# A change to a kernel

A Trainium2 kernel in raw Bass. Each change is traced through the code before it is run; then its result is given, and at the end why.

## The inputs

From the reference program:

~~~python
D_MODEL = 1024
BATCH = 1
SEQ = 512
DEPTH = 2
CHUNK = 64
N_META = 16
EPS = 1e-6
NEG = -1e30
D_FF = 2816
MIX_A = D_MODEL // 2
CONV_W = 3
B_HEADS = 8
B_KV_HEADS = 2
B_GROUP = B_HEADS // B_KV_HEADS
B_HEAD_DIM = 64
WINDOW = 128
WINDOW_CHUNKS = WINDOW // CHUNK
N_BUCKETS = 32
MAX_DIST = 128
POOL_WIDTH = D_MODEL // 2
POOL_GROUPS = 4
POOL_GROUP_DIM = POOL_WIDTH // POOL_GROUPS
POOL_WINDOWS = (2, 4, 8, 16)
M_HEADS = 4
M_HEAD_DIM = 128
M_WIDTH = M_HEADS * M_HEAD_DIM
N_EVEN = (DEPTH + 1) // 2
N_ODD = DEPTH // 2
EV_IN = 3 * MIX_A + B_HEADS * B_HEAD_DIM + 2 * B_KV_HEADS * B_HEAD_DIM
EV_CAT = MIX_A + B_HEADS * B_HEAD_DIM
OD_IN = POOL_WIDTH + 4 * M_WIDTH + 2 * M_HEADS
OD_CAT = POOL_WIDTH + M_WIDTH
kernel_name = 'hybrid_conv_swa_pool_mlstm_macaron'
_drawn_inputs = setup_inputs
def setup_inputs(seed: int = 0) -> dict:
    key = jax.random.key(seed)
    ks = jax.random.split(key, 17)
    f32 = jnp.float32
    def nrm(k, shape, s):
        return jax.random.normal(k, shape, f32) * s
    x = nrm(ks[0], (BATCH, SEQ, D_MODEL), 1.0)
    meta_tokens = nrm(ks[1], (N_META, D_MODEL), 1.0)
    rel_bias = nrm(ks[2], (N_BUCKETS, B_HEADS), 0.3)
    norm_gains = 1.0 + nrm(ks[3], (DEPTH, 3, D_MODEL), 0.02)
    final_norm = 1.0 + nrm(ks[4], (D_MODEL,), 0.02)
    ffn_w_gate = nrm(ks[5], (DEPTH, 2, D_MODEL, D_FF), D_MODEL ** -0.5)
    ffn_w_up = nrm(ks[6], (DEPTH, 2, D_MODEL, D_FF), D_MODEL ** -0.5)
    ffn_w_down = nrm(ks[7], (DEPTH, 2, D_FF, D_MODEL), D_FF ** -0.5)
    ev_w_in = nrm(ks[8], (N_EVEN, D_MODEL, EV_IN), D_MODEL ** -0.5)
    ev_conv_w = nrm(ks[9], (N_EVEN, CONV_W, MIX_A), CONV_W ** -0.5)
    ev_sinks = nrm(ks[10], (N_EVEN, B_HEADS), 0.5)
    ev_w_out = nrm(ks[11], (N_EVEN, EV_CAT, D_MODEL), EV_CAT ** -0.5)
    od_w_in = nrm(ks[12], (N_ODD, D_MODEL, OD_IN), D_MODEL ** -0.5)
    f_bias = jnp.broadcast_to(jnp.linspace(3.0, 6.0, M_HEADS, dtype=f32), (N_ODD, M_HEADS))
    od_b_gates = jnp.concatenate([jnp.zeros((N_ODD, M_HEADS), f32), f_bias], axis=-1) \
        + nrm(ks[13], (N_ODD, 2 * M_HEADS), 0.1)
    od_pool_w = nrm(ks[14], (N_ODD, POOL_GROUPS, POOL_GROUP_DIM, POOL_GROUP_DIM), POOL_GROUP_DIM ** -0.5)
    od_pool_scale = 0.5 + nrm(ks[15], (N_ODD, POOL_WIDTH), 0.05)
    od_w_out = nrm(ks[16], (N_ODD, OD_CAT, D_MODEL), OD_CAT ** -0.5)
    return {'x': x, 'meta_tokens': meta_tokens, 'rel_bias': rel_bias, 'norm_gains': norm_gains,
            'final_norm': final_norm, 'ffn_w_gate': ffn_w_gate, 'ffn_w_up': ffn_w_up, 'ffn_w_down': ffn_w_down,
            'ev_w_in': ev_w_in, 'ev_conv_w': ev_conv_w, 'ev_sinks': ev_sinks, 'ev_w_out': ev_w_out,
            'od_w_in': od_w_in, 'od_b_gates': od_b_gates, 'od_pool_w': od_pool_w,
            'od_pool_scale': od_pool_scale, 'od_w_out': od_w_out}
def setup_inputs(seed=0):
    import zlib
    import numpy as np
    out = dict(_drawn_inputs(seed))
    spreads = {}
    factors = {'final_norm': 2.871, 'ev_sinks': 8.0, 'od_pool_scale': 3.196}
    for name, (base, spread) in spreads.items():
        noise = np.random.default_rng([zlib.crc32(name.encode()), seed]).standard_normal(out[name].shape)
        drawn = base * np.exp(spread * noise) if base else spread * noise
        out[name] = __import__('jax').numpy.asarray(drawn.astype(out[name].dtype))
    for name, factor in factors.items():
        out[name] = (out[name] * factor).astype(out[name].dtype)
    return out
~~~

## The kernel

This version passes the check below. Parts that the changes do not touch are left out, as marked.

~~~python
import concourse.bass as bass
from concourse import mybir
from contextlib import ExitStack
F32 = mybir.dt.float32
F32R = mybir.dt.float32r
ALU = mybir.AluOpType
ACT = mybir.ActivationFunctionType
AX = mybir.AxisListType
P = 128
D_MODEL = 1024
D_FF = 2816
N_META = 16
# ... lines 13 to 16 left out
KT = D_MODEL // P
FT = D_FF // P
HALF = L // 2
BACK = 256
FRONT = L - BACK
# ... lines 22 to 125 left out
ENDS = ((N_META, N_META + BACK), (N_META + BACK, L))
# ... lines 127 to 135 left out
def trunk(nc, x_dram, gains, w_gu, w_dn, ev_in, ev_out, od_in, od_out, conv_w, sinks, rel_bias, gate_b, pool_w,
          pool_scale, ident_in, onehot_in, causal_in, sel_in, out):
    table_dram = nc.dram_tensor("bias_table", [P, 8, TABLE], F32, kind="Internal").ap()
    with ExitStack() as ctx:
# ... lines 140 to 152 left out
        rms = sb("rms", [P, L])
        gate = sb("gate", [P, L])
        ss = sb("ss", [P, L])
# ... lines 156 to 160 left out
        up = sb("up", [P, L])
# ... lines 162 to 168 left out
        ones = sb("ones", [P, P])
        ident = sb("ident", [P, P])
# ... lines 171 to 176 left out
        eps_sb = sb("eps_sb", [P, 1])
# ... lines 178 to 255 left out
        gates, f_abs, gates_low = sq, ss, up
        pool_u, pool_d = gate, (up[:, :], spare[:, 2, 0:L])
        o_sig, y_mem = ss, sq
        psum = ctx.enter_context(nc.psum_tensor("psum", [P, 8, 512], F32))
# ... lines 260 to 271 left out
        stat_done, root_ready, rms_ready = sem("stat_done"), sem("root_ready"), sem("rms_ready")
        silu_ready, hh_ready, hl_ready = sem("silu_ready"), sem("hh_ready"), sem("hl_ready")
        end_done, end_x, x_gained = sem("end_done"), sem("end_x"), sem("x_gained")
        out_ready, final_pool, rms_copied = sem("out_ready"), sem("final_pool"), sem("rms_copied")
# ... lines 276 to 279 left out
        probs_ready, pt_done, pt_ready = sem("probs_ready"), sem("pt_done"), sem("pt_ready")
        pv_done, at_h, at_l = sem("pv_done"), sem("at_h"), sem("at_l")
        z_ready, conv_ready, cv_h, cv_l = sem("z_ready"), sem("conv_ready"), sem("cv_h"), sem("cv_l")
        gates_ready, softplus_ready, rows_ready, rowexp_ready = sem("gates_ready"), sem("softplus_ready"), sem("rows_ready"), sem("rowexp_ready")
        cols_done, cols_ready = sem("cols_done"), sem("cols_ready")
        rows_zero, rows_high, rows_low, sel_ready = sem("rows_zero"), sem("rows_high"), sem("rows_low"), sem("sel_ready")
        tok_done, tok_ready, kw_ready = sem("tok_done"), sem("tok_ready"), sem("kw_ready")
        spread_done, darg_ready, decay_ready, qw_ready = sem("spread_done"), sem("darg_ready"), sem("decay_ready"), sem("qw_ready")
        h_turned, v_ones, vmeta_ready, kv_done = sem("h_turned"), sem("v_ones"), sem("vmeta_ready"), sem("kv_done")
        sd_ready, state_ready, num_done, outcome, h_ready = sem("sd_ready"), sem("state_ready"), sem("num_done"), sem("outcome"), sem("h_ready")
        pool_ready, pool_done, po_h, po_l = sem("pool_ready"), sem("pool_done"), sem("po_h"), sem("po_l")
        sig_ready, yd_ready, yd_h, yd_l = sem("sig_ready"), sem("yd_ready"), sem("yd_h"), sem("yd_l")
        a11_high, s3_high, s2_high = sem("a11_high"), sem("s3_high"), sem("s2_high")
        s1_high, s4_high, a22_high = sem("s1_high"), sem("s4_high"), sem("a22_high")
        s3_sum, s1_sum, s2_sum, s4_sum = sem("s3_sum"), sem("s1_sum"), sem("s2_sum"), sem("s4_sum")
        a11_low, s3_low, s2_low = sem("a11_low"), sem("s3_low"), sem("s2_low")
        s1_low, s4_low, a22_low = sem("s1_low"), sem("s4_low"), sem("a22_low")
        p1_done, p2_done, p3_done, p4_done = sem("p1_done"), sem("p2_done"), sem("p3_done"), sem("p4_done")
        p5_done, p6_done, p7_done = sem("p5_done"), sem("p6_done"), sem("p7_done")
        p1_copied, u_copied, p7_out, u_out = sem("p1_copied"), sem("u_copied"), sem("p7_out"), sem("u_out")
        c22_out, a_out, c21_out, b_scaled, b_up = sem("c22_out"), sem("a_out"), sem("c21_out"), sem("b_scaled"), sem("b_up")
        silu_a, silu_b, high_a, high_b = sem("silu_a"), sem("silu_b"), sem("high_a"), sem("high_b")
        xg_ready, t1_ready, t2_ready, t_ready = sem("xg_ready"), sem("t1_ready"), sem("t2_ready"), sem("t_ready")
        first_high, others_high, t1_negative = sem("first_high"), sem("others_high"), sem("t1_negative")
        form_ready, first_ready, u_added = sem("form_ready"), sem("first_ready"), sem("u_added")
        down_front, down_back, down_scaled = sem("down_front"), sem("down_back"), sem("down_scaled")
        table_kept = sem("table_kept")
        a12_split, b21_split = sem("a12_split"), sem("b21_split")
# ... lines 308 to 313 stand in the diff
            return (ap2d[:, N_META:L] if real else ap2d[:, 0:L]).rearrange("p (h t) -> p h t", h=2)
        def width(real):
            return BACK if real else HALF
        def std_product(f):
            return up2 if f == STD_F - 1 else up[:, :]
        def acc(slot, real=False):
            return psum[:, 2 * slot, 0:SEQ] if real else psum[:, 2 * slot:2 * slot + 2, 0:HALF]
        def parts(slot, real=False):
            if real:
                return [(psum[:, 2 * slot, 0:SEQ], slice(N_META, L))]
            return [(psum[:, 2 * slot + j, 0:HALF], slice(HALF * j, HALF * (j + 1))) for j in range(2)]
        def front(slot):
            return psum[:, 2 * slot, 0:FRONT]
        def back(slot, part):
            return psum[:, 2 * slot + 1, BACK * part:BACK * (part + 1)]
        def f32(ap):
            return ap.bitcast(F32)
        def ss_part(part):
            return ss_parts[:, part, :]
        def gain(v, m):
            return g_sb[:, bass.ds(KT * v + m, 1)]
        def a12_in(g):
            return first_12 if leads(g) else high_12
        def raw_quarter(kind, g):
            return raw[:, raw_slot(kind, g), :]
        def real_from(name):
            return name == "od_out" or name[:4] == "ffn3"
        def store(queue, first, count, a, b):
# ... lines 342 to 344 left out
        def _(sp):
# ... lines 346 to 398 left out
            for dst, src in ((ident[:, :], ident_in), (sink_sb[:, :], sinks), (conv_sb[:, :], conv_w),
# ... lines 400 to 443 left out
            a, b = ENDS[0]
            sp.wait_ge(out_ready, 4)
# ... lines 446 to 448 left out
            sp.wait_ge(out_ready, 6)
            store(sp, 6, 2, a, b)
            a, b = ENDS[1]
            for first, count, ready in ((0, 2, 2), (2, 2, 4), (6, 2, 6)):
                sp.wait_ge(out_ready, 6 + ready)
# ... lines 454 to 456 left out
        def _(act):
# ... lines 458 to 473 left out
            def warm(function):
# ... lines 475 to 477 left out
                act.activation(root_warm[:, at:at + 1], ones[:, 0:1], function)
# ... lines 479 to 533 left out
            def split_x(v, m, to):
                act.activation(to[:, m, 0, :], x[:, m, :], ACT.Copy, scale=gain(v, m)).then_inc(xh_ready, 1)
            def gained(v, m, real):
                at = B11 if m < 4 else B21
                act.activation(ff[:, at:at + 2, m % 4, 0:width(real)], halves(x[:, m, :], real), ACT.Copy,
                               scale=gain(v, m)).then_inc(xg_ready, 1)
            def first_forms(q, j, real):
# ... lines 541 to 543 left out
                act.activation(ff[:, T2, j, 0:w], ff[:, T1, j, 0:w], ACT.Copy, scale=-1.0).then_inc(t1_negative, 1)
# ... lines 545 to 555 left out
            def high_sum(v):
                act.wait_ge(ss_ready, KT * (v + 1))
                act.activation(ss_part(0), ss[:, :], ACT.Copy).then_inc(ss_high, 1)
            def root(v, real=False):
                act.wait_ge(stat_done, v + 1)
                act.activation(two(rms[:, :], real), acc(3, real), ACT.Sqrt, scale=1.0 / D_MODEL,
                               bias=eps_sb[:, 0:1]).then_inc(root_ready, 1)
            def pair_root(v, real):
                act.wait_ge(stat_done, v + 1)
                for h in range(2):
                    last = act.activation(halves(rms, real)[:, h, :], psum[:, 4 * h + 3, 0:width(real)], ACT.Sqrt,
                                          scale=1.0 / D_MODEL, bias=eps_sb[:, 0:1])
                last.then_inc(root_ready, 1)
# ... lines 569 to 579 left out
            def p7_copy(n, real):
                to = halves((up2 if n % 2 else gate2), real)[:, 1, :]
                act.wait_ge(p7_done, n + 1)
                act.activation(to, psum[:, 4 * (n % 2) + 3, 0:width(real)], ACT.Copy, scale=-1.0).then_inc(p7_out, 1)
            def u_negative(n, real):
                to = halves((up2 if n % 2 else gate2), real)[:, 0, :]
                act.wait_ge(p6_done, n + 1)
                act.activation(to, psum[:, 4 * (n % 2) + 2, 0:width(real)], ACT.Copy, scale=-1.0).then_inc(u_out, 1)
            def hidden_high(g, real, b):
# ... lines 589 to 593 left out
                else:
                    act.wait_ge(a_out, 2 * g + 2)
                    act.activation(hs[:, k, 0, lo:L], up[:, lo:L], ACT.Copy).then_inc(high_a, 1)
            def groups(q, p):
# ... lines 598 to 601 left out
                for g in range(first, end):
# ... lines 603 to 647 left out
                    act.activation(gate[:, lo:L], gate[:, lo:L], ACT.Silu).then_inc(silu_a, 1)
# ... lines 649 to 669 left out
            def down(q, p):
# ... lines 671 to 676 left out
                if last:
                    warm(ACT.Sqrt)
                for i in range(KT):
# ... lines 680 to 683 left out
                    if x_next and i == 7:
                        warm(ACT.Sqrt)
                    if not real:
                        act.wait_ge(chunk_done, n + 2 * i + 2)
                        act.wait_ge(acc_free, t + i)
                        act.activation(spare[:, 2, 0:BACK], back(i % 4, 1), ACT.Copy).then_inc(down_back, 1)
# ... lines 690 to 697 left out
                    elif last and i < KT - 1:
# ... lines 699 to 701 left out
                        act.activation(xm, xm, ACT.Copy, scale=gain(6, i)).then_inc(x_gained, 1)
# ... lines 703 to 722 left out
            def out_tiles(name, q):
                n, t, g, real = CHUNK[name], TILE[name], GROUP[q, 0][0], real_from(name)
                for i in range(KT):
                    if i == 7:
                        warm(ACT.Sqrt)
# ... lines 728 to 760 left out
            warm(ACT.Sqrt)
            act.wait_ge(ss_zero, 1)
            for m in range(KT):
                if m >= 2:
                    act.wait_ge(ss_ready, m - 1)
                act.activation((sq, up)[m % 2][:, :], x[:, m, :], ACT.Square).then_inc(sq_ready, 1)
            high_sum(0)
            act.activation(sq[0:8, 0:TABLE], table[:, :], ACT.Copy).then_inc(table_kept, 1)
            def std_silu(f):
                act.wait_ge(acc_free, 2 * f + 1)
                act.activation(gate[:, :], gate[:, :], ACT.Silu).then_inc(silu_ready, 1)
# ... lines 772 to 831 left out
            def exponents(i):
# ... lines 833 to 836 left out
                for e in range(nh):
                    row_p = probs[0:nq, i % 3, e * nk:(e + 1) * nk]
                    act.activation(row_p, row_p, ACT.Exp, bias=top[0:nq, i % 3, e:e + 1],
# ... lines 840 to 879 left out
            for s in range(OD_TILES):
                next_high(CHUNK["od_in"] + s)
                if s == 1:
# ... lines 883 to 887 left out
                    act.activation(f, f, ACT.Exp, scale=-1.0).then_inc(act_step, 1)
                    act.wait_ge(act_step, 2)
                    act.activation(f, f, ACT.Ln, bias=1.0).then_inc(softplus_ready, 1)
                if s == 5:
                    act.wait_ge(rows_ready, 1)
                    for c in range(MC):
                        t0 = N_META + P * c
                        last = act.activation(r_w[:, t0:t0 + P], r_m[:, t0:t0 + P], ACT.Exp, scale=-1.0,
                                              bias=m_prev[:, c + 1:c + 2])
                        if c < MC - 1:
                            act.activation(r_ws[:, t0:t0 + P], r_a[:, t0:t0 + P], ACT.Exp, bias=neg_end[:, c + 1:c + 2])
                    act.activation(r_ws[:, 0:N_META], r_a[:, 0:N_META], ACT.Exp, bias=neg_end[:, 0:1])
                    last.then_inc(act_step, 1)
                    act.activation(r_b[:, N_META:L], r_b[:, N_META:L], ACT.Exp, scale=-1.0).then_inc(rowexp_ready, 1)
                    act.wait_ge(rows_zero, 1)
                    act.activation(row_parts[0:MH, 0, :], r_m[:, N_META:L], ACT.Copy, scale=-1.0)
# ... lines 904 to 914 left out
                    act.activation(v_tok[:, 0:4, 0:P], psum[:, 7, :].rearrange("p (c d) -> p c d", c=4), ACT.Copy).then_inc(tok_ready, 1)
                if s in D_SLOT:
                    h = D_SLOT.index(s)
                    act.wait_ge(h_turned, h + 1)
                    act.activation(h_mem[:, h, :], psum[:, 4, :], ACT.Copy).then_inc(outcome, 1)
                if s in A2_SLOT:
                    h = A2_SLOT.index(s)
                    act.wait_ge(spread_done, h + 1)
                    act.activation(v_tok[0:N_META, 4, 0:P], psum[0:N_META, 7, 0:P], ACT.Copy).then_inc(vmeta_ready, 1)
                    act.wait_ge(darg_ready, h + 1)
                    act.activation(decay[:, :, :], decay[:, :, :], ACT.Exp).then_inc(decay_ready, 1)
                if s in POOL_SLOT:
                    g = POOL_SLOT.index(s)
                    act.wait_ge(pool_done, g + 1)
                    act.activation(hs[:, g, 0, N_META:L], psum[:, POOL_BANK[g], :], ACT.Copy,
                                   scale=pools_sb[:, g:g + 1]).then_inc(po_h, 1)
                if s >= 17:
                    h = s - 17
                    act.wait_ge(acc_free, TILE["od_in"] + s + 1)
                    act.activation(o_sig[:, N_META:L], o_sig[:, N_META:L], ACT.Sigmoid).then_inc(sig_ready, 1)
                    act.wait_ge(yd_ready, h + 1)
                    act.activation(hs[:, 4 + h, 0, N_META:L], y_mem[:, N_META:L], ACT.Copy).then_inc(yd_h, 1)
            out_tiles("od_out", 3)
            groups(3, 0)
            down(3, 0)
            groups(3, 1)
            down(3, 1)
            for h, (a, b) in enumerate(ENDS):
# ... lines 943 to 952 stand in the diff
        def _(pool):
            steps = [0]
            def link(ins):
                steps[0] += 1
                ins.then_inc(pool_step, 1)
                pool.wait_ge(pool_step, steps[0])
            def clear_ss(v):
                if v:
                    pool.wait_ge(stat_done, v)
                pool.memset(ss[:, :], 0.0).then_inc(ss_zero, 1)
                pool.wait_ge(ss_zero, v + 1)
            clear_ss(0)
            clear_ss(1)
            pool.memset(zbuf[:, 0:2], 0.0).then_inc(pool_step, 1)
            steps[0] += 1
            pool.wait_ge(pool_step, steps[0])
            for s in range(EV_TILES):
                if s == 4:
                    pool.wait_ge(acc_free, TILE["ev_in"] + 5)
                    for b in range(1, 4):
                        t0 = N_META + HD * (2 * b - 1)
                        pool.tensor_copy(k_band[:, b - 1, 0:N_META], kT[:, 0:N_META])
                        last = pool.tensor_copy(k_band[:, b - 1, N_META:KEYS], kT[:, t0:t0 + 3 * HD])
                    last.then_inc(band_ready, 1)
                if s == 5:
                    pool.wait_ge(acc_free, TILE["ev_in"] + 6)
                    for b in range(1, 4):
                        t0 = N_META + HD * (2 * b - 1)
# ... lines 981 to 990 left out
            for s in range(OD_TILES):
                if s == 0:
                    pool.wait_ge(chunk_done, CHUNK["od_in"])
                    pool.memset(v_tok[:, :, P:P + 1], 1.0).then_inc(v_ones, 1)
                    pool.memset(f32(row_parts[:, :, :]), 0.0).then_inc(rows_zero, 1)
                if s in A2_SLOT:
                    h = A2_SLOT.index(s)
                    pool.wait_ge(cols_ready, 3)
                    pool.wait_ge(tok_ready, 3 * h + 2)
                    for c in range(3):
                        pool.tensor_scalar(k_w[:, c, :], k_tok[:, c, :], cols[:, 4 + c, h:h + 1], None, ALU.mult)
                    pool.tensor_scalar(k_w[0:N_META, 3, :], k_tok[0:N_META, 3, :], cols[0:N_META, 7, h:h + 1],
                                       None, ALU.mult).then_inc(kw_ready, 1)
                if OD_ORDER[s][0] == "p":
                    g = OD_ORDER[s][1]
                    w = POOL_WINDOWS[g]
                    pool.wait_ge(acc_free, TILE["od_in"] + s + 1)
                    src, lo = pool_u[:, :], 1
                    for r in range(g + 1):
                        dst = spare[:, r % 2, 0:L]
                        link(pool.tensor_tensor(dst[:, lo:L], src[:, lo:L], src[:, lo - (1 << r):L - (1 << r)], ALU.add))
                        src, lo = dst, lo + (2 << r)
                    if g >= 2:
                        pool.wait_ge(pool_done, g - 1)
                    d = pool_d[g % 2]
                    link(pool.tensor_scalar(d[:, N_META:L], src[:, N_META:L], 1.0 / w, None, ALU.mult))
                    pool.tensor_tensor(d[:, N_META:L], d[:, N_META:L], pool_u[:, N_META:L],
                                       ALU.subtract).then_inc(pool_ready, 1)
            pool.wait_ge(yd_l, 4)
            clear_ss(5)
# ... lines 1021 to 1027 stand in the diff
        def _(dve):
            steps = [0]
            def link(ins):
                steps[0] += 1
                ins.then_inc(dve_step, 1)
                dve.wait_ge(dve_step, steps[0])
            def low(n):
                slot = n % RING
                dve.wait_ge(wh_ready, n + 1)
                w = chunk_cols(n)
                dve.tensor_tensor(wl[:, slot, 0:w], raw[:, slot, 0:w], f32(wh[:, slot, 0:w]), ALU.subtract).then_inc(wl_ready, 1)
            def low_gates(n):
                slot = n % RING
                dve.wait_ge(wh_ready, n + 1)
                beside = wh[:, slot, :].rearrange("p (k c) -> p k c", k=KT)
                source = raw[:, slot, :].rearrange("p (k c) -> p k c", k=KT)
                dve.tensor_tensor(beside[:, :, 64:100], source[:, :, 0:36], f32(beside[:, :, 0:36]),
                                  ALU.subtract).then_inc(wl_ready, 1)
            def next_low(n):
                if n + RING == CHUNK["od_in"]:
                    low_gates(n + RING)
                elif n + RING < CHUNKS:
                    low(n + RING)
            def low_a11(g):
                dve.wait_ge(a11_high, g + 1)
                dve.tensor_tensor(wl[:, 4, :], raw_quarter("a11", g), f32(wh[:, 4, :]), ALU.subtract).then_inc(a11_low, 1)
            def sum_s3(g):
                dve.wait_ge(raw_in[raw_slot("a11", g)], RAW_COUNT["a11", g])
# ... lines 1056 to 1119 left out
            def add_square(v, i, real=False):
                lo = N_META if real else 0
                dve.wait_ge(sq_ready, i + (KT * v + 1))
                dve.tensor_tensor(ss[:, lo:L], ss[:, lo:L], sq[:, lo:L], ALU.add).then_inc(ss_ready, 1)
                dve.wait_ge(ss_ready, i + (KT * v + 1))
            def low_sum(v):
                dve.wait_ge(ss_high, SPLIT[v] + 1)
                dve.tensor_tensor(ss_part(1), ss[:, :], f32(ss_part(0)), ALU.subtract).then_inc(ss_low, 1)
# ... lines 1128 to 1166 left out
            def norm(v, real=False):
                dve.wait_ge(root_ready, v + 1)
                lo = N_META if real else 0
                dve.reciprocal(rms[:, lo:L], rms[:, lo:L]).then_inc(rms_ready, 1)
                dve.wait_ge(rms_ready, v + 1)
            def scaled(dst, slot, real=False):
                return dve.tensor_tensor(dst, acc(slot, real), two(rms[:, :], real), ALU.mult)
# ... lines 1174 to 1178 left out
            def down_residual(m, slot):
                downs[0] += 1
                dve.scalar_tensor_tensor(out=gate[:, 0:FRONT], in0=front(slot), scalar=0.5, in1=rms[:, 0:FRONT],
                                         op0=ALU.mult, op1=ALU.mult)
                dve.wait_ge(down_back, downs[0])
                dve.tensor_tensor(gate[:, FRONT:L], back(slot, 0), spare[:, 2, 0:BACK], ALU.add).then_inc(down_front, 1)
                dve.wait_ge(down_front, downs[0])
                dve.scalar_tensor_tensor(out=gate[:, FRONT:L], in0=gate[:, FRONT:L], scalar=0.5, in1=rms[:, FRONT:L],
                                         op0=ALU.mult, op1=ALU.mult).then_inc(down_scaled, 1)
                dve.wait_ge(down_scaled, downs[0])
                return dve.tensor_tensor(x[:, m, :], x[:, m, :], gate[:, :], ALU.add)
            def real_residual(m, slot):
                downs[0] += 1
                dve.scalar_tensor_tensor(out=gate[:, N_META:L], in0=acc(slot, True), scalar=0.5, in1=rms[:, N_META:L],
                                         op0=ALU.mult, op1=ALU.mult).then_inc(down_scaled, 1)
                dve.wait_ge(down_scaled, downs[0])
                return dve.tensor_tensor(x[:, m, N_META:L], x[:, m, N_META:L], gate[:, N_META:L], ALU.add)
            def rows_a(base, real):
                return psum[:, base:base + 2, 0:width(real)]
            def c22(n, real):
# ... lines 1199 to 1201 left out
                if leads(g):
                    u = halves((up2 if n % 2 else gate2), real)[:, 0, :]
                    bank = psum[:, 4 * (n % 2) + 1, 0:width(real)]
# ... lines 1205 to 1207 left out
                    dve.tensor_tensor(bank, bank, u, ALU.subtract).then_inc(u_added, 1)
# ... lines 1209 to 1217 left out
            def gate_a_out(g, real):
                dve.wait_ge(p3_done, 2 * g + 1)
                dve.tensor_tensor(halves(gate, real), rows_a(0, real), halves(rms, real), ALU.mult).then_inc(a_out, 1)
            def up_a_out(g, real):
                dve.wait_ge(p3_done, 2 * g + 2)
                dve.wait_ge(silu_a, g + 1)
                dve.tensor_tensor(halves(up, real), rows_a(4, real), halves(gate, real), ALU.mult).then_inc(a_out, 1)
            def gate_b_scale(g, real):
                lo = N_META if real else 0
                dve.wait_ge(c21_out, 2 * g + 1)
                dve.tensor_tensor(gate2[:, lo:L], gate2[:, lo:L], rms[:, lo:L], ALU.mult).then_inc(b_scaled, 1)
# ... lines 1229 to 1233 left out
            def hidden_low(g, real, b):
# ... lines 1235 to 1239 left out
                else:
                    dve.wait_ge(high_a, g + 1)
                    source = up
# ... lines 1243 to 1391 left out
            def std_gate(f):
                dve.wait_ge(chunk_done, 2 * f + 1)
                scaled(two(gate[:, :]), 2 * f % 4).then_inc(acc_free, 1)
            def std_up(f):
                dve.wait_ge(chunk_done, 2 * f + 2)
                dve.wait_ge(silu_ready, f + 1)
                dve.tensor_tensor(two(std_product(f)), acc((2 * f + 1) % 4), two(gate[:, :]), ALU.mult).then_inc(acc_free, 1)
# ... lines 1399 to 1401 left out
            dve.memset(eps_sb[:, :], EPS)
            dve.memset(ones[:, :], 1.0).then_inc(ones_set, 1)
            dve.wait_ge(ones_set, 1)
            dve.tensor_copy(ones_r[:, :], ones[:, :]).then_inc(ones_set, 1)
# ... lines 1406 to 1417 left out
            for m in range(KT):
                dve.wait_ge(sq_ready, m + 1)
                dve.tensor_tensor(ss[:, :], ss[:, :], (sq, up)[m % 2][:, :], ALU.add).then_inc(ss_ready, 1)
# ... lines 1421 to 1478 left out
            def softmax_scores(i):
# ... lines 1480 to 1482 left out
                if b is not None:
                    scores = psum[:, 4:6, :].rearrange("p b (h k) -> p (b h) k", h=2)[:, :, 0:nk]
                    bias = (bias_0 if b == 0 else bias_n)[:, 4 * hh_i:4 * hh_i + 4, :]
# ... lines 1486 to 1498 left out
                else:
                    dve.scalar_tensor_tensor(out=pr, in0=scores, scalar=HD ** -0.5, in1=bias, op0=ALU.mult,
                                             op1=ALU.add).then_inc(s_used, 1)
                dve.wait_ge(s_used, i + 1)
                link(dve.tensor_reduce(tp, pr, AX.X, ALU.max))
                link(dve.tensor_tensor(tp, tp, sk, ALU.max))
                link(dve.tensor_scalar(tp, tp, -1.0, None, ALU.mult))
                dve.tensor_tensor(sink_e[0:nq, i % 3, 0:nh], sk, tp, ALU.add).then_inc(top_ready, 1)
            def softmax_probs(i):
# ... lines 1508 to 1512 left out
                link(dve.tensor_tensor(tt, tt, sink_e[0:nq, i % 3, 0:nh], ALU.add))
                link(dve.reciprocal(tt, tt))
# ... lines 1515 to 1528 left out
            def conv_taps(j):
                dve.wait_ge(z_ready, j + 1)
                y = conv_x[:, :]
                link(dve.tensor_scalar(y, zbuf[:, 0:L], conv_sb[:, 3 * j:3 * j + 1], None, ALU.mult))
                for tap in (1, 2):
                    link(dve.scalar_tensor_tensor(out=y, in0=zbuf[:, tap:tap + L], scalar=conv_sb[:, 3 * j + tap:3 * j + tap + 1],
# ... lines 1535 to 1544 left out
            for s in range(EV_TILES):
# ... lines 1546 to 1560 left out
                if s == 4:
                    dve.wait_ge(bias_in, 48)
                    for e in range(8):
                        dve.tensor_scalar(bias_n[:, e, 0:N_META], ones[:, 0:N_META], rb_far[:, e:e + 1], None, ALU.mult)
                    dve.memset(bias_n[0:HD, :, KEYS - HD:KEYS], NEG)
                    dve.memset(bias_n[HD:P, :, N_META:N_META + HD], NEG)
                    link(dve.memset(bias_0[0:HD, :, N_META + HD:N_META + P], NEG))
# ... lines 1568 to 1579 left out
            def gate_biases():
                link(dve.scalar_tensor_tensor(out=gates[0:36, :], in0=gates[0:36, :], scalar=gateb_sb[0:36, 0:1],
                                              in1=gates_low[0:36, :], op0=ALU.add, op1=ALU.add))
                dve.tensor_scalar(m_prev[:, 0:1], ones[0:MH, 0:1], 0.0, None, ALU.mult).then_inc(gates_ready, 1)
            gate_spans = [(0, N_META)] + [(N_META + P * c, P) for c in range(MC)]
            def forget_sums():
                dve.wait_ge(softplus_ready, 1)
                link(dve.scalar_tensor_tensor(out=r_m[:, :], in0=gates[32:36, :], scalar=0.0, in1=f_abs[32:36, :],
                                              op0=ALU.min, op1=ALU.subtract))
                for t0, w in gate_spans:
                    last = dve.tensor_tensor_scan(r_b[:, t0:t0 + w], ones[0:MH, 0:w], r_m[:, t0:t0 + w], 0.0, ALU.mult, ALU.add)
                link(last)
                link(dve.tensor_tensor(r_a, gates[0:MH, :], r_b[:, :], ALU.subtract))
            def running_max(first, end_span):
                for c in range(first, end_span):
                    t0, w = gate_spans[c]
                    link(dve.tensor_tensor_scan(r_m[:, t0:t0 + w], r_a[:, t0:t0 + w], r_a[:, t0:t0 + w],
# ... lines 1597 to 1599 left out
                    link(dve.tensor_tensor(m_prev[:, c + 1:c + 2], r_b[:, end:end + 1], r_m[:, end:end + 1], ALU.add))
# ... lines 1601 to 1613 left out
            def scores_and_states(h):
# ... lines 1615 to 1620 left out
                kv = [psum[:, bank, at:at + P + 1] for bank in (6, 7) for at in (0, 256)]
                link(dve.tensor_copy(state[:, 0, :], kv[0]))
                for c in range(1, MC):
                    ins = dve.scalar_tensor_tensor(out=state[:, c, :], in0=state[:, c - 1, :], scalar=dec[:, c - 1:c],
                                                   in1=kv[c], op0=ALU.mult, op1=ALU.add)
                    if c < MC - 1:
                        link(ins)
                ins.then_inc(state_ready, 1)
            def memory_out(h):
                dve.wait_ge(outcome, 2 * h + 1)
                link(dve.tensor_tensor(den[:, :], den[:, :], cols[:, 8:8 + MC, h], ALU.max))
                link(dve.reciprocal(den[:, :], den[:, :]))
# ... lines 1633 to 1638 left out
            for s in range(OD_TILES):
# ... lines 1640 to 1643 left out
                if s == 0:
                    dve.tensor_tensor(two(gates_low[0:36, :]), psum[64:100, 2 * slot:2 * slot + 2, 0:HALF],
                                      two(rms[64:100, :]), ALU.mult)
                    dve.tensor_tensor(two(gates[0:36, :]), psum[0:36, 2 * slot:2 * slot + 2, 0:HALF], two(rms[0:36, :]),
                                      ALU.mult).then_inc(acc_free, 1)
                    dve.wait_ge(acc_free, t + 1)
                elif kind in "kvq":
                    if g >= 2:
                        dve.wait_ge(kv_done, g - 1)
                    if kind == "q":
                        dve.tensor_tensor(mqT[:, g % 2, :], acc(slot, True), rms[:, N_META:L], ALU.mult).then_inc(acc_free, 1)
# ... lines 1655 to 1691 left out
                if s in B_SLOT:
                    scores_and_states(B_SLOT.index(s))
                if s in POOL_SLOT:
                    g = POOL_SLOT.index(s)
                    dve.wait_ge(po_h, g + 1)
                    dve.scalar_tensor_tensor(out=hs[:, g, 1, N_META:L], in0=psum[:, POOL_BANK[g], :], scalar=pools_sb[:, g:g + 1],
                                             in1=f32(hs[:, g, 0, N_META:L]), op0=ALU.mult, op1=ALU.subtract).then_inc(po_l, 1)
                if s >= 17:
                    h = s - 17
                    dve.wait_ge(sig_ready, h + 1)
                    dve.wait_ge(outcome, 2 * h + 2)
                    dve.tensor_tensor(y_mem[:, N_META:L], o_sig[:, N_META:L], h_mem[:, h, :], ALU.mult).then_inc(yd_ready, 1)
                    dve.wait_ge(yd_h, h + 1)
                    dve.tensor_tensor(hs[:, 4 + h, 1, N_META:L], y_mem[:, N_META:L], f32(hs[:, 4 + h, 0, N_META:L]),
                                      ALU.subtract).then_inc(yd_l, 1)
            out_tiles("od_out", 3)
            groups(3, 0)
            down(3, 0)
            groups(3, 1)
            down(3, 1)
            def last_residual(h):
                a, b = ENDS[h]
                dve.wait_ge(end_done, h + 1)
                downs[0] += 1
                dve.scalar_tensor_tensor(out=gate[:, a:b], in0=psum[:, 6 + h, 0:BACK], scalar=0.5, in1=rms[:, a:b],
                                         op0=ALU.mult, op1=ALU.mult).then_inc(down_scaled, 1)
                dve.wait_ge(down_scaled, downs[0])
                dve.tensor_tensor(x[:, KT - 1, a:b], x[:, KT - 1, a:b], gate[:, a:b], ALU.add).then_inc(end_x, 1)
# ... lines 1720 to 1730 stand in the diff
                a, b = ENDS[h]
                dve.wait_ge(rms_copied, h + 1)
                dve.wait_ge(end_x, h + 1)
                dve.tensor_tensor(x[:, 6, a:b], x[:, 6, a:b], psum[:, 2 + h, 0:BACK], ALU.mult).then_inc(out_ready, 1)
                dve.scalar_tensor_tensor(out=x[:, 7, a:b], in0=x[:, 7, a:b], scalar=gain(6, 7), in1=psum[:, 2 + h, 0:BACK],
                                         op0=ALU.mult, op1=ALU.mult).then_inc(out_ready, 1)
            last_residual(0)
            dve.wait_ge(up_squares, 1)
            dve.tensor_tensor(ss[:, ENDS[0][0]:ENDS[0][1]], ss[:, ENDS[0][0]:ENDS[0][1]], up[:, ENDS[0][0]:ENDS[0][1]],
                              ALU.add).then_inc(ss_ready, 1)
            last_norm(0)
            last_residual(1)
            last_tiles(0)
            last_norm(1)
            last_tiles(1)
        @block.tensor
        def _(pe):
            def passes(outs, slot, col, both, k, start, stop, beside=False, at=None):
                w = slice(col * P, (col + 1) * P)
                at = k if at is None else at
                steps = ((wh, 0), (wh, 1)) if beside else ((wh, 0), (wh, 1), (wl, 0))
                for p, (weights, part) in enumerate(steps):
                    for dst, tok in outs:
                        last = pe.matmul(dst, weights[:, slot, w], both[:, at, part, tok],
                                         start=start and p == 0, stop=stop and p == len(steps) - 1)
                return last
            def ffn_passes(acc_at, slot, col, both, k, start, stop):
                w = slice(col * P, (col + 1) * P)
# ... lines 1759 to 1784 left out
            def sums(v, slot, real=False):
# ... lines 1786 to 1790 left out
                last.then_inc(stat_done, 1)
# ... lines 1792 to 1794 left out
            def pair_sums(v, real):
# ... lines 1796 to 1799 left out
                lo, w = (N_META, BACK) if real else (0, HALF)
                for h in range(2):
                    last = pe.matmul(psum[:, 4 * h + 3, 0:w], ones[:, :], ss[:, lo + w * h:lo + w * (h + 1)], start=True, stop=True)
                last.then_inc(stat_done, 1)
            def product(weights, slot, s, x_form, bank, start, real, q=None):
                w = width(real)
                for j in range(4):
# ... lines 1807 to 1810 left out
                    pe.matmul(psum[:, bank, 0:w], wh[:, slot, cols], high_x, start=start and j == 0, stop=False,
                              skip_group_check=True)
                    pe.matmul(psum[:, bank, 0:w], wh[:, slot, cols], low_x, start=False, stop=False, skip_group_check=True)
                    last = pe.matmul(psum[:, bank, 0:w], wl[:, slot, cols], high_x, start=False, stop=j == 3,
# ... lines 1815 to 1830 left out
            def p7(n, real, q=None):
# ... lines 1832 to 1835 left out
                if leads(g) and PASS_OF[g][1] == 0 and PASS_OF[g][0]:
                    pe.wait_ge(root_ready, V_FFN[PASS_OF[g][0]] + 1)
# ... lines 1838 to 1987 left out
            for _ in range(10):
                pe.matmul(psum[:, 7, 0:P], ones[:, :], ones[:, :], start=True, stop=True)
            for c in range(2 * STD_F):
                free(c)
                if c == 3:
                    pe.wait_ge(root_ready, 1)
# ... lines 1994 to 1999 left out
            def v_transposes():
                pe.wait_ge(acc_free, TILE["ev_in"] + 6)
                pe.wait_ge(far_ready, 1)
                for b in range(4):
                    t0 = N_META + P * b
                    pe.transpose(psum[:, 6, P * b:P * (b + 1)], vT[:, t0:t0 + P], ident[:, :])
                for b in range(3):
                    pe.transpose(psum[0:80, 7, P * b:P * (b + 1)], far_src[:, b, :], ident[:, :])
                pe.transpose(psum[0:N_META, 7, 3 * P:4 * P], vT[:, 0:N_META], ident[:, :]).then_inc(vt_done, 1)
# ... lines 2009 to 2031 left out
            def transpose_probs(i):
# ... lines 2033 to 2038 left out
                if b is None:
                    for e in range(8):
                        last = pe.transpose(psum[0:N_META, 7, N_META * e:N_META * (e + 1)],
                                            probs[0:N_META, i % 3, N_META * e:N_META * (e + 1)], ident[0:N_META, 0:N_META])
# ... lines 2043 to 2046 left out
                for e in range(4):
                    pr = probs[:, i % 3, e * nk:(e + 1) * nk]
                    pe.transpose(psum[0:far, 7, P * e:P * (e + 1)], pr[:, 0:far], ident[:, :])
                    last = pe.transpose(psum[:, 6, P * e:P * (e + 1)], pr[:, far:nk], ident[:, :])
# ... lines 2051 to 2076 left out
            for s in range(EV_TILES):
                t = TILE["ev_in"] + s
                free(t)
                if s == 3:
                    pe.wait_ge(root_ready, 2)
# ... lines 2082 to 2102 left out
            def turn_columns():
                pe.wait_ge(rowexp_ready, 1)
                pe.wait_ge(acc_free, TILE["od_in"] + 4)
                for c in range(MC):
                    t0 = N_META + P * c
                    pe.transpose(psum[:, 5, MH * c:MH * (c + 1)], r_a[:, t0:t0 + P], ident[0:MH, 0:MH])
                    if c < 3:
                        pe.transpose(psum[:, 5, MH * (4 + c):MH * (5 + c)], r_ws[:, t0:t0 + P], ident[0:MH, 0:MH])
                    pe.transpose(psum[:, 5, MH * (8 + c):MH * (9 + c)], r_b[:, t0:t0 + P], ident[0:MH, 0:MH])
                pe.transpose(psum[0:N_META, 5, MH * 7:MH * 8], r_ws[:, 0:N_META], ident[0:MH, 0:MH]).then_inc(cols_done, 1)
            def token_major(h):
# ... lines 2114 to 2122 left out
                for c in range(3):
                    t0 = N_META + P * c
                    pe.transpose(psum[:, 4, P * c:P * (c + 1)], mkT[:, j, t0:t0 + P], ident[:, :])
                pe.transpose(psum[0:N_META, 4, 3 * P:4 * P], mkT[:, j, 0:N_META], ident[:, :])
                for c in range(4):
                    t0 = N_META + P * c
                    last = pe.transpose(psum[:, 7, P * c:P * (c + 1)], mvT[:, j, t0:t0 + P], ident[:, :])
                last.then_inc(tok_done, 1)
            def spread(h):
# ... lines 2132 to 2137 left out
                for j, bank in enumerate((5, 6)):
                    pe.matmul(psum[:, bank, :], sel[:, h, :], row_parts[:, j, :], start=True, stop=True)
                pe.transpose(psum[0:N_META, 7, 0:P], mvT[:, h % 2, 0:N_META], ident[:, :]).then_inc(spread_done, 1)
            def scores_and_updates(h):
# ... lines 2142 to 2151 left out
                for c, (kc, vc, rows) in enumerate(((3, 4, N_META), (0, 0, P), (1, 1, P), (2, 2, P))):
                    bank, at = 6 + c // 2, 256 * (c % 2)
                    last = pe.matmul(psum[:, bank, at:at + P + 1], k_w[0:rows, kc, :], v_tok[0:rows, vc, :],
# ... lines 2155 to 2163 left out
            def turn_back(h):
# ... lines 2165 to 2169 left out
                for c in range(MC):
                    last = pe.transpose(psum[:, 4, P * c:P * (c + 1)], h_tok[:, c, :], ident[:, :])
# ... lines 2172 to 2180 left out
            for s in range(OD_TILES):
                t = TILE["od_in"] + s
                free(t)
                if s == 3:
                    pe.wait_ge(root_ready, 5)
# ... lines 2186 to 2193 left out
                    pooled(POOL_SLOT.index(s))
                if s in C_SLOT:
                    memory(C_SLOT.index(s))
                if s in A_SLOT:
                    token_major(A_SLOT.index(s))
                if s in D_SLOT:
                    turn_back(D_SLOT.index(s))
                if s in A2_SLOT:
                    spread(A2_SLOT.index(s))
                if s in B_SLOT:
                    scores_and_updates(B_SLOT.index(s))
            def odd_ready(k):
                if k < 4:
                    pe.wait_ge(po_l, k + 1)
                else:
                    pe.wait_ge(yd_l, k - 3)
            for m in range(KT):
                mixed("od_out", m, odd_ready, real=True)
            ffn(3, 0)
            ffn(3, 1)
            free(TILES - 1)
            wide = PASS_F[1] // 2
            for h, (a, b) in enumerate(ENDS):
                for part in range(2):
                    n = CHUNKS - 2 + part
                    pe.wait_ge(wl_ready, n + 1)
                    for k in range(wide * part, wide * (part + 1)):
                        if h == 1 and k == 5:
# ... lines 2222 to 2234 stand in the diff
    import numpy as np
    import concourse.bacc as bacc
    from concourse.bass_utils import run_bass_kernel_spmd
    f = np.float32
    def tiles(w):
        k, m = w.shape
        return np.ascontiguousarray(w.reshape(k // P, P, m // P, P).transpose(2, 1, 0, 3).reshape(m // P, P, k))
    def columns(v):
        return v.reshape(-1, P).T
    x_t = np.concatenate([np.asarray(meta_tokens), np.asarray(x)[0]], axis=0).T.reshape(KT, P, L).transpose(1, 0, 2)
    gains = np.concatenate([columns(np.asarray(norm_gains).reshape(-1)), columns(np.asarray(final_norm))], axis=1)
    gate_up = np.stack([np.asarray(ffn_w_gate), np.asarray(ffn_w_up)], axis=2)
    gate_up = gate_up.reshape(4, 2, KT, P, FT, P).transpose(0, 4, 1, 3, 2, 5).reshape(4 * CHUNKS_UP, P, CW)
    down = np.asarray(ffn_w_down).reshape(4, FT, P, KT, P).transpose(0, 3, 2, 1, 4).reshape(4 * KT, P, D_FF)
    pair = [h for t in range(4) for h in (t, t + 4)]
    head_cols = np.concatenate([np.arange(HD) + HD * h for h in pair])
    order = [tile + 4 * half for tile, half in (head_place(0, e) for e in range(8))]
    tile_cols = np.arange(P)
    ev_cols = [1536 + head_cols, 2048 + tile_cols, 2176 + tile_cols]
    for j in range(4):
        ev_cols += [1024 + P * j + tile_cols, P * j + tile_cols, 512 + P * j + tile_cols]
    ev_i = tiles(np.asarray(ev_w_in)[0][:, np.concatenate(ev_cols)])
    ev_o = tiles(np.asarray(ev_w_out)[0][np.concatenate([512 + head_cols, np.arange(512)])])
    w = np.asarray(od_w_in)[0]
    gate_w = np.zeros((D_MODEL, P), f)
    gate_w[:, 0:MH], gate_w[:, 32:32 + MH] = w[:, 2560:2564], w[:, 2564:2568]
    at = {"p": 0, "q": 512, "k": 1024, "v": 1536, "o": 2048}
    od_cols = [at[kind] + P * j + tile_cols for kind, j in OD_ORDER[1:]]
# ... lines 2263 to 2275 left out
    data = {
# ... lines 2277 to 2282 left out
        "ident": np.eye(P, dtype=f), "onehot": onehot, "causal": causal, "sel": sel,
# ... lines 2284 to 2294 left out
    return np.ascontiguousarray(y.reshape(D_MODEL, SEQ).T)[None]
~~~

## The check

Each version is built for the chip and then run in the instruction-level simulator with its race detector on. The run must end, and the outputs must be finite and agree with the reference within bounds. A version can fail by a data race, a semaphore race, a deadlock, NaN or inf, wrong values, a read of memory that it has not written, or a refusal by the build. The simulator fills memory that was never written with NaN and refuses most reads of bytes that still belong to an earlier tile.

## Change 1, to the kernel above

~~~diff
--- before.py
+++ after.py
@@ -308,6 +308,10 @@
         block = ctx.enter_context(nc.Block())
         def token_chunks():
             return psum[:, 5:7, :].rearrange("p b (i t) -> p (b i) t", i=2)[:, :, 0:P + 1]
+        def end_roots():
+            return gate[:, BACK:BACK + 2]
+        def end_diagonals():
+            return gate[:, 0:BACK]
         def two(ap2d, real=False):
             return ap2d[:, N_META:L] if real else ap2d.rearrange("p (a b) -> p a b", a=2)
         def halves(ap2d, real):
@@ -943,10 +947,16 @@
                 act.wait_ge(end_x, h + 1)
                 act.activation(up[:, a:b], x[:, KT - 1, a:b], ACT.Square).then_inc(up_squares, 1)
                 act.wait_ge(stat_done, 7 + h)
-                act.activation(rms[:, a:b], psum[:, h, 0:BACK], ACT.Sqrt, scale=1.0 / D_MODEL,
-                               bias=eps_sb[:, 0:1]).then_inc(root_ready, 1)
-                act.wait_ge(rms_ready, 7 + h)
-                act.activation(psum[:, 2 + h, 0:BACK], rms[:, a:b], ACT.Copy).then_inc(rms_copied, 1)
+                if h:
+                    act.activation(end_roots(), psum[:, 4:6, 0], ACT.Sqrt, scale=1.0 / D_MODEL,
+                                   bias=eps_sb[:, 0:1]).then_inc(root_ready, 1)
+                    act.wait_ge(rms_copied, 3)
+                    act.activation(rms[:, a:b], psum[:, 1, 0:BACK], ACT.Copy).then_inc(rms_ready, 1)
+                else:
+                    act.activation(rms[:, a:b], psum[:, 0, 0:BACK], ACT.Sqrt, scale=1.0 / D_MODEL,
+                                   bias=eps_sb[:, 0:1]).then_inc(root_ready, 1)
+                    act.wait_ge(rms_ready, 7)
+                    act.activation(psum[:, 2, 0:BACK], rms[:, a:b], ACT.Copy).then_inc(rms_copied, 1)
             act.wait_ge(final_pool, 4)
             store(act, 4, 2, a, b)
         @block.gpsimd
@@ -1021,7 +1031,7 @@
             clear_ss(6)
             pool.wait_ge(x_gained, KT - 1)
             for h, (a, b) in enumerate(ENDS):
-                pool.wait_ge(rms_ready, 7 + h)
+                pool.wait_ge(rms_ready, 7 + 2 * h)
                 for m in (4, 5):
                     pool.tensor_tensor(x[:, m, a:b], x[:, m, a:b], rms[:, a:b], ALU.mult).then_inc(final_pool, 1)
         @block.vector
@@ -1720,11 +1730,20 @@
             def last_norm(h):
                 a, b = ENDS[h]
                 dve.wait_ge(root_ready, 7 + h)
-                dve.reciprocal(rms[:, a:b], rms[:, a:b]).then_inc(rms_ready, 1)
-                dve.wait_ge(rms_ready, 7 + h)
-                dve.wait_ge(x_gained, KT - 1)
-                dve.tensor_tensor(x[:, 0, a:b], x[:, 0, a:b], rms[:, a:b], ALU.mult).then_inc(out_ready, 1)
-                dve.wait_ge(rms_copied, h + 1)
+                if h:
+                    link(dve.reciprocal(end_roots(), end_roots()))
+                    for c in range(2):
+                        last = dve.tensor_scalar(end_diagonals()[:, P * c:P * (c + 1)], ident[:, :], end_roots()[:, c:c + 1], None, ALU.mult)
+                    last.then_inc(rms_ready, 1)
+                    dve.wait_ge(x_gained, KT - 1)
+                    dve.wait_ge(rms_copied, 2)
+                    dve.tensor_tensor(x[:, 0, a:b], x[:, 0, a:b], psum[:, 3, 0:BACK], ALU.mult).then_inc(out_ready, 1)
+                else:
+                    dve.reciprocal(rms[:, a:b], rms[:, a:b]).then_inc(rms_ready, 1)
+                    dve.wait_ge(rms_ready, 7)
+                    dve.wait_ge(x_gained, KT - 1)
+                    dve.tensor_tensor(x[:, 0, a:b], x[:, 0, a:b], rms[:, a:b], ALU.mult).then_inc(out_ready, 1)
+                    dve.wait_ge(rms_copied, 1)
                 for m in (1, 2, 3):
                     dve.tensor_tensor(x[:, m, a:b], x[:, m, a:b], psum[:, 2 + h, 0:BACK], ALU.mult).then_inc(out_ready, 1)
             def last_tiles(h):
@@ -2222,13 +2241,19 @@
                             pe.wait_ge(ss_ready, KT * 7)
                             pe.matmul(psum[:, 0, 0:BACK], ones[:, :], ss[:, ENDS[0][0]:ENDS[0][1]],
                                       start=True, stop=True).then_inc(stat_done, 1)
-                            pe.matmul(psum[:, 1, 0:BACK], ones[:, :], ss[:, a:b], start=True, stop=False)
+                            for c in range(2):
+                                pe.matmul(psum[:, 4 + c, 0:1], ss[:, a + P * c:a + P * (c + 1)], ones[:, 0:1], start=True, stop=False)
                         last = passes([(psum[:, 6 + h, 0:BACK], slice(a, b))], n % RING, k - wide * part, hs, k,
                                       k == 0, k == 2 * wide - 1)
                 last.then_inc(end_done, 1)
             pe.wait_ge(up_squares, 2)
-            pe.matmul(psum[:, 1, 0:BACK], ones[:, :], up[:, ENDS[1][0]:ENDS[1][1]],
-                      start=False, stop=True).then_inc(stat_done, 1)
+            for c in range(2):
+                last = pe.matmul(psum[:, 4 + c, 0:1], up[:, ENDS[1][0] + P * c:ENDS[1][0] + P * (c + 1)], ones[:, 0:1],
+                                 start=False, stop=True)
+            last.then_inc(stat_done, 1)
+            pe.wait_ge(rms_ready, 8)
+            for bank in (3, 1):
+                pe.matmul(psum[:, bank, 0:BACK], ones[:, :], end_diagonals(), start=True, stop=True).then_inc(rms_copied, 1)
 def kernel(x, meta_tokens, rel_bias, norm_gains, final_norm, ffn_w_gate, ffn_w_up, ffn_w_down, ev_w_in, ev_conv_w,
            ev_sinks, ev_w_out, od_w_in, od_b_gates, od_pool_w, od_pool_scale, od_w_out):
     import math
~~~

### Trace

1. The diff, hunk by hunk.
- Hunk 1: new views `end_roots()` = `gate[:, 256:258]` and `end_diagonals()` = `gate[:, 0:256]`.
- Hunk 2 (ScalarE): h=0 is unchanged. For h=1, Sqrt of `psum[:, 4:6, 0]` goes into `end_roots()`, then a wait on `rms_copied` 3, then a copy of bank 1 to `rms[:, a:b]` that increments `rms_ready`.
- Hunk 3 (GpSimd): the `rms_ready` waits become 7 and 9.
- Hunk 4 (VectorE): for h=1, a reciprocal of the roots, two diagonal blocks built from `ident`, `rms_ready` +1, a wait on `rms_copied` 2, and tile 0 scaled from bank 3.
- Hunk 5 (TensorE): the half-1 statistics go to banks 4 and 5, column 0. Two new matmuls into banks 3 and 1 each increment `rms_copied`.

2. Sizes. L = 16 + 512 = 528 and BACK = 256, so ENDS = ((16, 272), (272, 528)). `end_diagonals()` covers gate columns 0..255 and `end_roots()` covers 256..257. Both overlap `gate[:, 16:272]`, the scratch of `last_residual(0)`, and neither overlaps 272..527.

3. Values. `matmul(psum[:, 4+c, 0:1], ss[:, a+128c : a+128(c+1)], ones[:, 0:1])` yields, on partition t, the sum over partitions of ss for token 272+128c+t. The `up` matmul adds the squares of tile 7 with `start=False`. Each c has its own bank, so one `start=True` does not clear the other's bits. The interleaved `passes` for h=1 write bank 7 only. Sqrt and reciprocal give r[t, c]. Diagonal block c holds ident[p, j]·r[p, c], and `ones.T @ diag` gives r[j, c] at column 128c+j on every partition, which is the factor for token 272+128c+j. The arithmetic is right.

4. Semaphore counts. Before the end, `rms_ready` is 6, as the old wait `7 + h` implies.
- `rms_ready`: 7 from the h=0 reciprocal, 8 from the diagonal `tensor_scalar`, 9 from the ScalarE copy. That copy sits behind `rms_copied` 3, which sits behind TensorE's `wait_ge(rms_ready, 8)`, so 8 precedes 9. GpSimd's wait for 9 means `rms[:, 272:528]` is filled.
- `rms_copied`: 1 from ScalarE at h=0, then 2 (bank 3) and 3 (bank 1) from TensorE. Is 1 ordered before 2? VectorE passes `wait_ge(rms_copied, 1)` in `last_norm(0)` before it issues the instruction that raises `rms_ready` to 8, so it is. The Trainium skill, TensorE page, states that matmuls start and end in program order, so 2 precedes 3.
- `last_tiles(1)` waits for `rms_copied` 2, which is bank 3. `stat_done` 8 and `root_ready` 8 each keep a single increment.

5. Deadlock? The chain is `end_x` 2 → `up_squares` 2 → `stat_done` 8 → `root_ready` 8 → `rms_ready` 8 → `rms_copied` 2, 3 → `rms_ready` 9 → `final_pool` 4. Every link is fed by an instruction earlier in the chain, so there is no cycle.

6. Writes into `gate`. ScalarE writes 256..257 after `wait_ge(end_x, 2)`. The last use of those columns in the printed lines is the add of `last_residual(0)`, which incremented `end_x` to 1 on completion, so the write is ordered behind it. VectorE's reciprocal follows `root_ready` 8, and `link` orders the pointer scalar for the two `tensor_scalar` calls. Those calls overwrite 0..255, which the same add last read. That add is covered through `end_x` → ScalarE → `root_ready` 8. The read of `gate[:, 272:528]` in `last_residual(1)` touches other columns.

7. The diagonal pair. Only c=1 carries `then_inc(rms_ready, 1)`, and TensorE reads both blocks. The passing code has the same shape in `forget_sums` (`link(last)` after several scans) and in ScalarE's `pair_root`. More directly, the Trainium skill, PSUM page, says the VectorE queue is strict FIFO and that an attached increment fires on completion. The blocks are disjoint, so there is no read-after-write between them, and the increment on the later one closes this.

8. Banks 4 and 5, which are new at this point. They are written at h=1, k=5. With `acc(slot, True)` = bank 2·slot and slot i % 4, the last `down` uses bank 4 for tiles 2 and 6, and tile 7 is left to the end section. Has VectorE finished reading tile 6's bank 4 before this write? `pe.wait_ge(ss_ready, KT * 7)` stands directly before it. That count, 56, is reached by the add of `up` after `last_residual(0)`. VectorE issued that add after `wait_ge(down_scaled, …)` of tile 6's `real_residual`, whose `scalar_tensor_tensor` is the reader of bank 4. So the read is complete. Bank 5 is not used by real accumulators, and earlier readers on ScalarE (`u_negative` and `p7_copy` among them, which read banks 2, 3, 6, 7) lie before the down pass. The bodies of `free` and `c22` are left out. ScalarE reads both banks after `stat_done` 8, on the c=1 matmul, which completes after c=0.

9. Banks 3 and 1.
- Bank 3 was formerly written by ScalarE and is now written by TensorE after `rms_ready` 8. VectorE reads it only after `rms_copied` 2.
- Bank 1 is written by the next matmul while VectorE may already read bank 3, which is a different bank. ScalarE reads bank 1 after `rms_copied` 3 and no other engine touches it, which is why two banks are filled.
- VectorE's reads of bank 2 in `last_tiles(0)` concern another bank.

10. The overwrite of `rms[:, 272:528]`. Its last reader is the `scalar_tensor_tensor` of `last_residual(1)`, which completes before `end_x` 2 and so long before ScalarE's copy. GpSimd at h=0 reads 16..271 only. With the in-place reciprocal on half 1 removed, VectorE's and ScalarE's waits on `rms_ready` 8 go with it; `x_gained` is still awaited, and tile 7 still waits for `end_x` 2 in `last_tiles`.

11. Reads of `ss`. The stationary reads of `ss[:, 272:528]` follow the same `ss_ready` 56 wait that guarded the old moving read, and nothing writes that half afterwards. `up[:, 272:528]` follows `up_squares` 2.

12. Legality.
- `psum[:, 4:6, 0]` is a [128, 2] read stepping one bank; the Trainium skill, SBUF page, reports ScalarE PSUM reads with a 2 KiB step landing in the next bank.
- The output shape [128, 2] matches.
- An fp32 stationary operand of 128 columns from SBUF is also used in `pair_sums`. A one-column fp32 output starts 4-byte aligned and lies inside one bank.
- `ident` and the scalar both start at partition 0.
- Is an accumulation group left open across other matmuls? The old bank 1 group was open over the same `passes` and was closed with `stop=True`, and both new groups are closed the same way.
- The `sb` default dtype is left out; `gate` is used as plain fp32 in the printed lines.

13. Weighing. No certain fault is found. The riskiest new access is TensorE's early write into bank 4, which `pe.wait_ge(ss_ready, KT * 7)` closes. Next is the reuse of `gate[:, 0:258]`, which `act.wait_ge(end_x, h + 1)` and `root_ready` 8 close. A small risk remains of a builder refusal of the one-column matmul. The forecast is that the version passes.

Verdict before the run: it passes the check (chance of passing: 82 in 100).

### Result

The version passed the check. It also gave the right result on a Trainium2 chip.

## Why change 1 passed

A near version failed with a data race:

~~~text
PsumBankConflict: PSUM bank conflict (core 0): Activation READ(psum) and the earlier DVE READ(psum) both use PSUM bank 3, partitions 0-31, and nothing orders them: the earlier instruction is DVE instruction #1826 and engine Activation is only synchronized with DVE instructions through #1822.
Prior Instruction I-8713 : DVE TensorTensor out=[dt.float32@x_set+1856:[[4224, 128], [1, 256]]] in=[dt.float32@x_set+1856:[[4224, 128], [1, 256]], dt.float32@psum_set+1536:[[4096, 128], [1, 256]]] op=AluOpType.mult  update:S[out_ready]++1
[cut]
~~~

From that version to this one:

~~~diff
--- before.py
+++ after.py
@@ -951,6 +951,6 @@
                     act.activation(end_roots(), psum[:, 4:6, 0], ACT.Sqrt, scale=1.0 / D_MODEL,
                                    bias=eps_sb[:, 0:1]).then_inc(root_ready, 1)
-                    act.wait_ge(rms_copied, 2)
-                    act.activation(rms[:, a:b], psum[:, 3, 0:BACK], ACT.Copy).then_inc(rms_ready, 1)
+                    act.wait_ge(rms_copied, 3)
+                    act.activation(rms[:, a:b], psum[:, 1, 0:BACK], ACT.Copy).then_inc(rms_ready, 1)
                 else:
                     act.activation(rms[:, a:b], psum[:, 0, 0:BACK], ACT.Sqrt, scale=1.0 / D_MODEL,
@@ -2253,5 +2253,6 @@
             last.then_inc(stat_done, 1)
             pe.wait_ge(rms_ready, 8)
-            pe.matmul(psum[:, 3, 0:BACK], ones[:, :], end_diagonals(), start=True, stop=True).then_inc(rms_copied, 1)
+            for bank in (3, 1):
+                pe.matmul(psum[:, bank, 0:BACK], ones[:, :], end_diagonals(), start=True, stop=True).then_inc(rms_copied, 1)
 def kernel(x, meta_tokens, rel_bias, norm_gains, final_norm, ffn_w_gate, ffn_w_up, ffn_w_down, ev_w_in, ev_conv_w,
            ev_sinks, ev_w_out, od_w_in, od_b_gates, od_pool_w, od_pool_scale, od_w_out):
~~~

The exposed place is the half-1 scale factor, which two engines need from PSUM at the same time. VectorE multiplies `x` tiles by `psum[:, 3, 0:BACK]` after `rms_copied` 2, and ScalarE copies the factor into `rms[:, a:b]` for GpSimd.

The rule comes from the Trainium skill, PSUM page: two engines on one bank × quadrant at once raise `PSUM_COLLISION`, reads against reads included. The message reports two reads of one bank and the same partitions that nothing orders.

The near version filled bank 3 only. ScalarE ran `act.wait_ge(rms_copied, 2)` and read `psum[:, 3, 0:BACK]`, and VectorE was released by the same count. The message names this pair: an Activation read against a DVE TensorTensor multiply that updates `out_ready`. Offset 1856 = 3·528 + 272 is `x[:, 3, 272:528]`, and PSUM offset 1536 = 3·512 is bank 3. So the VectorE side is the m = 3 multiply of `last_norm(1)`, and ScalarE had no wait covering it.

This version closes it with `for bank in (3, 1):`, which gives each engine its own bank. ScalarE reads `psum[:, 1, 0:BACK]` after `act.wait_ge(rms_copied, 3)`, the increment attached to the bank 1 matmul. In the earlier kernel ScalarE wrote bank 3 and VectorE read it only after `rms_copied`, so the two never overlapped.

The trace in hindsight. Step 9 decided it: VectorE alone reads bank 3 and ScalarE alone reads bank 1.

Step 12's "An fp32 stationary operand of 128 columns from SBUF is also used in `pair_sums`" is true, but of `ones`: there `ss` is the moving operand, so the line does not show `ss` in the stationary place.

Step 6 is false for columns 0..15 in "0..255, which the same add last read": that add read `gate[:, 16:272]`, as step 2 has it.

Step 8 rested on left-out lines for the `i % 4` slots of the real `down`, for `free` and for part of `c22`. Its "The bodies of `free` and `c22` are left out" is false in part: some lines of `c22` are printed, and in them VectorE reads and writes bank 1 or 5. The printed `up_a_out` also reads banks 4 and 5 on VectorE, and step 8 weighs neither. Step 7 leaned partly on passing-code shapes. Step 13 ranked the bank 4 write as riskiest and did not list the bank 3 read pair.

The build and the chip run settle the one-column matmul, the bank-stepped Sqrt read and the dtype doubt.

To carry over. When a change lets a matmul produce a PSUM value that both ScalarE and VectorE read, check that each reader has its own bank or that a semaphore orders the two reads. Waiting on the same producer count orders neither reader against the other.
